# A change to a kernel

A Trainium2 kernel in raw Bass. Each change is traced through the code before it is run; then its result is given, and at the end why.

## The inputs

From the reference program:

~~~python
D_MODEL = 1024
BATCH = 1
SEQ = 512
DEPTH = 2
DEC_BATCH = 1
DEC_SEQ = 64
PAST_LEN = 256
CHUNK = 64
N_MEM = 256
HEAD_DIM = 64
SB_HEADS = 8
SB_WIDTH = SB_HEADS * HEAD_DIM
CONV_WIDTH = 256
CONV_K = 3
HG_HEADS = 4
HG_WIDTH = HG_HEADS * HEAD_DIM
MIX_WIDTH = SB_WIDTH + CONV_WIDTH + HG_WIDTH
MEM_HEADS = 4
MEM_HEAD_DIM = D_MODEL // MEM_HEADS
D_FF = 2816
Q_BLOCK = 128
N_SUBLAYERS = 4
EPS = 1e-6
F_FLOOR = 1e-30
IN_SPLITS = (SB_WIDTH,) * 3 + (CONV_WIDTH,) * 3 + (HG_WIDTH,) * 4
IN_WIDTH = sum(IN_SPLITS)
IN_OFFSETS = tuple(int(o) for o in np.cumsum(IN_SPLITS)[:-1])
kernel_name = "hybrid_stream_sb_conv_hgrn2_step"
_drawn_inputs = setup_inputs
def setup_inputs(seed: int = 0) -> dict:
    key = jax.random.key(seed)
    ks = jax.random.split(key, 32)
    f32 = jnp.float32
    def nrm(k, shape, scale=1.0):
        return jax.random.normal(k, shape, f32) * scale
    def wt(k, shape, fan_in):
        return jax.random.normal(k, shape, f32) * fan_in ** -0.5
    def gain(k, shape):
        return 1.0 + 0.01 * jax.random.normal(k, shape, f32)
    return {
        "x_prompt": nrm(ks[0], (BATCH, SEQ, D_MODEL)),
        "x_sample": nrm(ks[1], (DEC_BATCH, DEC_SEQ, D_MODEL)),
        "mem_prompt": nrm(ks[2], (BATCH, N_MEM, D_MODEL)),
        "cache_sb_k": nrm(ks[3], (DEPTH, DEC_BATCH, PAST_LEN, SB_HEADS, HEAD_DIM)),
        "cache_sb_v": nrm(ks[4], (DEPTH, DEC_BATCH, PAST_LEN, SB_HEADS, HEAD_DIM)),
        "cache_mem_k": nrm(ks[5], (DEPTH, DEC_BATCH, N_MEM, MEM_HEADS, MEM_HEAD_DIM)),
        "cache_mem_v": nrm(ks[6], (DEPTH, DEC_BATCH, N_MEM, MEM_HEADS, MEM_HEAD_DIM)),
        "state_conv": nrm(ks[7], (DEPTH, DEC_BATCH, CONV_K - 1, CONV_WIDTH)),
        "state_hgrn": nrm(ks[8], (DEPTH, DEC_BATCH, HG_HEADS, HEAD_DIM, HEAD_DIM), 0.5),
        "norm_pre": gain(ks[9], (DEPTH, N_SUBLAYERS, D_MODEL)),
        "norm_post": gain(ks[10], (DEPTH, N_SUBLAYERS, D_MODEL)),
        "ffn1_gu": wt(ks[11], (DEPTH, D_MODEL, 2 * D_FF), D_MODEL),
        "ffn1_down": wt(ks[12], (DEPTH, D_FF, D_MODEL), D_FF),
        "w_in": wt(ks[13], (DEPTH, D_MODEL, IN_WIDTH), D_MODEL),
        "conv_w": wt(ks[14], (DEPTH, CONV_K, CONV_WIDTH), CONV_K),
        "hg_lb": nrm(ks[15], (DEPTH, HG_WIDTH), 0.1),
        "hg_norm": gain(ks[16], (DEPTH, HG_WIDTH)),
        "w_out": wt(ks[17], (DEPTH, MIX_WIDTH, D_MODEL), MIX_WIDTH),
        "mem_norm": gain(ks[18], (DEPTH, D_MODEL)),
        "w_mk": wt(ks[19], (DEPTH, D_MODEL, D_MODEL), D_MODEL),
        "w_mv": wt(ks[20], (DEPTH, D_MODEL, D_MODEL), D_MODEL),
        "w_mq": wt(ks[21], (DEPTH, D_MODEL, D_MODEL), D_MODEL),
        "w_mo": wt(ks[22], (DEPTH, D_MODEL, D_MODEL), D_MODEL),
        "ffn2_gu": wt(ks[23], (DEPTH, D_MODEL, 2 * D_FF), D_MODEL),
        "ffn2_down": wt(ks[24], (DEPTH, D_FF, D_MODEL), D_FF),
    }
def setup_inputs(seed=0):
    import zlib
    import numpy as np
    out = dict(_drawn_inputs(seed))
    spreads = {}
    factors = {'norm_post': 3.597, 'hg_norm': 8.0, 'mem_norm': 4.87, 'cache_sb_k': 3.784}
    for name, (base, spread) in spreads.items():
        noise = np.random.default_rng([zlib.crc32(name.encode()), seed]).standard_normal(out[name].shape)
        drawn = base * np.exp(spread * noise) if base else spread * noise
        out[name] = __import__('jax').numpy.asarray(drawn.astype(out[name].dtype))
    for name, factor in factors.items():
        out[name] = (out[name] * factor).astype(out[name].dtype)
    return out
~~~

## The kernel

This version passes the check below. Parts that the changes do not touch are left out, as marked.

~~~python
from contextlib import ExitStack
import concourse.bass as bass
from concourse import mybir
F32 = mybir.dt.float32
F32R = mybir.dt.float32r
BF16 = mybir.dt.bfloat16
U8 = mybir.dt.uint8
ALU = mybir.AluOpType
ACT = mybir.ActivationFunctionType
AX = mybir.AxisListType
P = 128
D = 1024
DEPTH = 2
KD = D // P
SEQ, DEC, PAST, NMEM = 512, 64, 256, 256
T = SEQ + DEC
# ... lines 17 to 20 left out
SBH, HD = 8, 64
NCH = SEQ // P
# ... lines 23 to 27 left out
Q0, B0, HQ0, K0, C0, HF0, H0, HG0, V0, HI0 = 0, 4, 6, 8, 12, 14, 16, 18, 20, 24
IN_PLACE = ([Q0 + i for i in range(4)] + [K0 + i for i in range(4)] + [V0 + i for i in range(4)]
            + [B0, B0 + 1, C0, C0 + 1, H0, H0 + 1, HQ0, HQ0 + 1, HF0, HF0 + 1, HI0, HI0 + 1, HG0, HG0 + 1])
NIN = len(IN_PLACE)
PHASES = [("F1", 2 * KF, KD), ("D1", 2 * KD, KU), ("IN", NIN, KD), ("OUT", KD, KD), ("MK", KD, KD),
          ("MV", KD, KD), ("MQ", KD, KD), ("MO", KD, KD), ("F2", 2 * KF, KD), ("D2", 2 * KD, KU)]
# ... lines 34 to 39 stand in the diff
    return l * UNITS + sum(n for _, n, _ in PHASES[:names.index(phase)])
def tile_base(l, phase):
    names = [p[0] for p in PHASES]
    return l * NT + sum(TILES[n] for n in names[:names.index(phase)])
# ... lines 44 to 49 left out
def hybrid_trunk(nc, i, o):
    ctx = ExitStack()
    with ctx:
        def place(name, shape, dt, words):
            return nc.alloc_sbuf_tensor_at(name, shape, dt, offset=16512 + 4 * words)
        x = place("x", [P, KD, T], F32, 0)
        H = KD * T
        h_hi = place("h_hi", [P, KD, T], F32R, H)
        h_lo = place("h_lo", [P, KD, T], F32R, H + KD * T)
        y = place("y", [P, KD, T], F32, H + KD * T)
        G = H + 2 * KD * T
        a_hi = place("a_hi", [P, KF, T], F32R, G)
        a_lo = place("a_lo", [P, KF, T], F32R, G + KF * T)
        proj = place("proj", [P, NIN, T], F32, G)
# ... lines 64 to 66 left out
        vtok = place("vtok", [P, NCH + 1, 512], F32, g)
        itok = place("itok", [P, NCH + 1, 256], F32, g + 2560)
        kf = place("kf", [P, 2, T], F32, g + 3840)
        ot = place("ot", [P, 2, T], F32, g + 4992)
        kpast = place("kpast", [P, 4, PAST], F32, g + 6144)
        vpast = place("vpast", [P, 2, 512], F32, g + 7168)
        kpast_tok = place("kpast_tok", [P, 2, 512], F32, g + 8192)
        cu = place("cu", [P, 2, T + 4], F32, H)
        ct = place("ct", [P, 2, T], F32, H + 1160)
        ktok = place("ktok", [P, NCH + 1, 512], F32, H + 4608)
        bT = place("bT", [P, 2, T], F32, H)
        hE = place("hE", [P, 2, T], F32, H + 1152)
        hQ = place("hQ", [P, 2, T], F32, H + 2304)
        hK = place("hK", [P, 2, T], F32, H + 3456)
        sacc = place("sacc", [P, NCH * 512 + 256], F32, H + 4608)
        kotok = place("kotok", [P, NCH + 1, 256], F32, H + 6912)
# ... lines 83 to 91 stand in the diff
        mtok = place("mtok", [P, 2, D], F32, G + 9216)
        m_hi = place("m_hi", [P, KD, NMEM], F32R, G + 11264)
        m_lo = place("m_lo", [P, KD, NMEM], F32R, G + 13312)
# ... lines 95 to 98 left out
        pr = [place(f"pr{s}", [P, MH, NMEM], F32, H + 1024 * s) for s in range(2)]
        pT = place("pT", [P, 8, T], F32, H + 2048)
        mvT = place("mvT", [P, KD, NMEM], F32, G + 4608)
        xtok = place("xtok", [P, NCH + 1, D], F32, G)
# ... lines 103 to 121 left out
        identb = place("identb", [P, P], BF16, m0 + 1144)
        negb = place("negb", [P, P], BF16, m0 + 1208)
        ident, ntri, nones, ones, bones = (cst[:, n, :] for n in range(5))
# ... lines 125 to 128 left out
        mss = small[:, 21:23]
        mtk, rtok, ntk = small[:, 34:39], small[:, 39:44], small[:, 44:49]
        ebl = small[:, 24:34]
# ... lines 132 to 142 stand in the diff
        xin_l = sem("x_loaded")
        w_l = [sem(f"w_loaded{s}") for s in range(2)]
        whi_r, wlo_r = sem("w_hi_ready"), sem("w_lo_ready")
        unit_d = sem("unit_products_done")
        tile_e = sem("psum_tile_emptied")
        mkv_e = sem("memory_tile_emptied")
        sq_r, acc_r, ms_r, rs_r, mt_r, y0_r, rt_r, bc_d = (sem(n) for n in ("square_ready", "squares_added", "mean_square_ready",
                                                            "rinv_ready", "mean_squares_by_token", "root_estimated", "root_refined", "rinv_spread"))
        x_r, hi_r, lo_r, y_r = sem("x_ready"), sem("h_hi_ready"), sem("h_lo_ready"), sem("y_scaled")
        xt_d = sem("x_transposed")
        par_d, par_r = sem("gains_transposed"), sem("gains_ready")
        sg_r, ut_r, pr_r, ahi_r, alo_r = (sem(n) for n in ("silu_ready", "up_ready", "inner_ready",
                                                                 "a_hi_ready", "a_lo_ready"))
        dch, ach, pch = sem("vector_step"), sem("scalar_step"), sem("pool_step")
        cache_l, conv_l = sem("caches_loaded"), sem("conv_state_loaded")
        tp_d, tp_e = sem("token_major_done"), sem("token_major_emptied")
        kout_s = sem("k_rows_stored")
        mixst_s = sem("mix_outputs_stored")
        cu_r, cvr, cvhi = sem("conv_input_ready"), sem("conv_ready"), sem("conv_hi_ready")
        sig_r, f_r, ln_r = sem("sigmoids_ready"), sem("forget_ready"), sem("logs_ready")
        e_in, e_r, qk_r = sem("decay_exponent_ready"), sem("decay_ready"), sem("decayed_qk_ready")
        sc_d, sc_e = sem("scores_done"), sem("scores_kept")
        kk_r, kt_d, kt_e = sem("kout_ready"), sem("kout_transposed"), sem("kout_emptied")
        ho_d, ho_e, hs_d, hs_r = sem("hg_out_done"), sem("hg_out_emptied"), sem("hg_state_done"), sem("hg_state_ready")
# ... lines 167 to 175 stand in the diff
            sem(n) for n in ("cache_k_loaded", "cache_v_loaded", "cache_k_transposed", "cache_k_emptied",
                             "k_rows_done", "k_rows_emptied", "mem_k_stored", "mem_v_stored"))
        qx_r = sem("queries_ready")
        xs_d, mx_r, xe_r, pn_r, pt_d, pt_e, xa_d, xahi_r, xalo_r = (
            sem(n) for n in ("x_scores_done", "x_max_ready", "x_exp_ready", "x_probs_ready", "probs_transposed",
                             "probs_emptied", "x_attended", "x_attended_hi", "x_attended_lo"))
        yt_d, yt_e, y_s = sem("y_transposed"), sem("y_emptied"), sem("y_stored")
# ... lines 183 to 188 left out
        halves = lambda ap: ap.rearrange("p (h t) -> p h t", h=2)
        POST = {"D1": 0, "OUT": 1, "MO": 2, "D2": 3}
        NU = DEPTH * UNITS
# ... lines 192 to 204 stand in the diff
            def view(w):
                return w.rearrange("(k p) m -> p k m", p=P)
            def stream(a, n, kt, src):
# ... lines 208 to 218 left out
            for l in range(DEPTH):
                for f, (pu, pd, gu, dn) in enumerate((("F1", "D1", i["ffn1_gu"], i["ffn1_down"]),
# ... lines 221 to 231 left out
        def _(pe):
            mm = nc.tensor.matmul
# ... lines 234 to 254 left out
            def mean_square(n):
# ... lines 256 to 261 left out
                for part in parts:
                    if part is not parts[0]:
                        pe.wait_ge(sq_r, KD * (n + 1))
                    for b in range(NXA):
                        c0 = b * P if b < NCH else T - P
# ... lines 267 to 316 left out
            for l in range(DEPTH):
# ... lines 318 to 336 left out
                for kind in range(3):
                    for b in range(NXA):
                        if n >= 4:
                            pe.wait_ge(tp_e, 17 * l + n - 3)
                        c0 = b * P if b < NCH else SEQ
# ... lines 342 to 356 left out
                for lev in range(LEVELS):
# ... lines 358 to 363 left out
                    for c in range(NXA if lev < LEVELS - 1 else NCH):
                        if n >= 4:
                            pe.wait_ge(sc_e, (5 * LEVELS - 1) * l + n - 3)
                        nt, c0 = rows(c), c * P
# ... lines 368 to 383 left out
                for c in range(NXA):
                    nt, c0 = rows(c), c * P
# ... lines 386 to 391 left out
                    for h in range(4):
                        e, j = 64 * (h % 2), h // 2
                        inter = c > 0
                        m = mm(ob[e:e + 64, j * P:j * P + nt], itok[:, c, h * 64:(h + 1) * 64],
                               sacc[:, c * 512 + (2 * (h % 2) + j) * nt:c * 512 + (2 * (h % 2) + j + 1) * nt], start=True, stop=not inter)
                        if inter:
                            m = mm(ob[e:e + 64, j * P:j * P + nt], st[e:e + 64, j, :], hQ[e:e + 64, j, c0:c0 + nt],
# ... lines 399 to 402 left out
                    for h in range(4):
                        e, j = 64 * (h % 2), h // 2
                        m = mm(sbk[e:e + 64, j * 64:(j + 1) * 64], kotok[0:nt, c, h * 64:(h + 1) * 64],
# ... lines 406 to 408 left out
                for j in range(2):
                    for h in range(2):
                        m = mm(PX[j][:, h, 0:HT], bones, hE[:, j, h * HT:(h + 1) * HT], start=True, stop=True)
                m.then_inc(oms_d, 1)
                pe.wait_ge(hgo_r, l + 1)
# ... lines 414 to 486 stand in the diff
                pn = 4 * l + 1
                pe.wait_ge(avhi_r, NJ * (l + 1))
                pe.wait_ge(avlo_r, NJ * (l + 1))
# ... lines 490 to 496 left out
                for n in range(4):
                    if n >= 2:
                        pe.wait_ge(mlo_r, 4 * l + n - 1)
                    for q in range(2):
                        for b in range(2):
                            m = nc.tensor.transpose(BK[2 + n % 2][:, (2 * q + b) * P:(2 * q + b + 1) * P],
# ... lines 503 to 549 left out
                def x_scores(b):
                    nt, c0 = rows(b), b * P
# ... lines 552 to 575 left out
                for n in range(8):
# ... lines 577 to 579 left out
                    for grp in range(2):
                        v = mv_p if grp == 0 else mv_s
                        c0, nt = (0, SEQ) if grp == 0 else (SEQ, DEC)
# ... lines 583 to 606 left out
        def _(act):
            A = nc.scalar.activation
            chain = [0]
            def link(ins):
                chain[0] += 1
                ins.then_inc(ach, 1)
                act.wait_ge(ach, chain[0])
# ... lines 614 to 622 left out
            def square_to(n, k):
# ... lines 624 to 628 left out
                if c >= 2:
                    n2, k2 = (c - 2) // (KD - 1), (c - 2) % (KD - 1) + 1
# ... lines 631 to 687 left out
            for l in range(DEPTH):
# ... lines 689 to 697 left out
                for n in range(17):
# ... lines 699 to 704 left out
                    else:
                        q = 2 * (n - 15)
                        A(kpast[:, q:q + 2, :], BK[n % 4].rearrange("p (q t) -> p q t", q=2), ACT.Copy).then_inc(tp_e, 1)
# ... lines 708 to 713 left out
                A(kf[:, :, :], hf, ACT.Sigmoid, scale=-1.0).then_inc(sig_r, 1)
                A(bT[:, :, :], hf, ACT.Sigmoid).then_inc(sig_r, 1)
                act.wait_ge(f_r, l + 1)
                A(hE[:, :, :], bT[:, :, :], ACT.Ln).then_inc(ln_r, 1)
                A(hQ[:, :, :], hK[:, :, :], ACT.Ln, scale=1.0 / LN_SPLIT).then_inc(ln_r, 1)
                for lev in range(1, LEVELS + 2):
# ... lines 720 to 723 left out
                    if lev < LEVELS:
                        link(A(hE[:, :, :], hE[:, :, :], ACT.Abs))
                        A(hE[:, :, :], hE[:, :, :], ACT.Exp, scale=-1.0).then_inc(e_r, 1)
                    elif lev == LEVELS:
                        A(hE[:, :, :], bT[:, :, :], ACT.Exp).then_inc(e_r, 1)
                    else:
                        A(hE[:, :, :], hE[:, :, :], ACT.Exp, scale=-1.0).then_inc(e_r, 1)
                for c in range(NXA):
                    act.wait_ge(kt_d, NXA * l + c + 1)
                    A(kotok[0:rows(c), c, :], BK[c % 4][0:rows(c), 0:256], ACT.Copy).then_inc(kt_e, 1)
                for c in range(NXA):
                    act.wait_ge(ho_d, NXA * l + c + 1)
                    A(ot[:, :, c * P:c * P + rows(c)], BK[4 + c % 2][:, 0:256].rearrange("p (j t) -> p j t", j=2)[:, :, 0:rows(c)],
# ... lines 737 to 742 left out
                for j in range(2):
                    A(halves(hQ[:, j, :]), PX[j][:, :, 0:HT], ACT.Sqrt, scale=1.0 / HD, bias=eps).then_inc(ors_r, 1)
                act.wait_ge(kt_d, NXA * (l + 1))
                A(hK[:, :, :], proj[:, HG0:HG0 + 2, :], ACT.Silu).then_inc(ors_r, 1)
# ... lines 747 to 789 stand in the diff
                    else:
# ... lines 791 to 801 stand in the diff
                for b in range(2):
                    A(mk_s[:, 4 * b:4 * b + 4, :].rearrange("p k n -> p (k n)"), mtok[:, b, :], ACT.Square,
                      accum_out=mss[:, b:b + 1]).then_inc(mss_r, 1)
                act.wait_ge(mss_r, 2 * (l + 1))
                A(mss, mss, ACT.Sqrt, scale=1.0 / D, bias=eps).then_inc(mrs_r, 1)
# ... lines 807 to 812 left out
                for n in range(4):
                    act.wait_ge(mt_d, 4 * l + n + 1)
                    for q in range(2):
                        ins = A(m_hi[:, 2 * n + q, :], BK[2 + n % 2][:, q * 256:(q + 1) * 256], ACT.Copy, scale=gmem(l, 2 * n + q))
                    ins.then_inc(mhi_r, 1)
                a = unit_base(l, "MK")
                for m in range(2 * KD):
# ... lines 820 to 823 left out
                    if m < KD:
                        A(mk_p[:, m, :], PL[s][:, 0, 0:NMEM], ACT.Copy).then_inc(mkv_e, 1)
                    else:
                        A(mvT[:, m - KD, :], PL[s][:, 0, 0:NMEM], ACT.Copy).then_inc(mkv_e, 1)
# ... lines 828 to 833 left out
                for n in range(4):
                    act.wait_ge(ck_d, 4 * l + n + 1)
                    A(mk_s[:, 2 * n:2 * n + 2, :], BK[2 + n % 2].rearrange("p (q t) -> p q t", q=2), ACT.Copy).then_inc(ck_e, 1)
                for n in range(8):
                    act.wait_ge(kr_d, 8 * l + n + 1)
                    A((mtok if n < 4 else mv_p)[:, n // 2 % 2, (n % 2) * 512:(n % 2 + 1) * 512], BK[2 + n % 2], ACT.Copy).then_inc(kr_e, 1)
                def x_exp(b):
                    nt, c0 = rows(b), 4 * (b % 2)
                    act.wait_ge(mx_r, NXA * l + b + 1)
                    for h in range(MH):
                        A(pr[b % 2][0:nt, h, :], PL[b % 2][0:nt, h // 2, (h % 2) * NMEM:(h % 2 + 1) * NMEM], ACT.Exp,
                          scale=1.0 / 16.0, bias=mx[0:nt, c0 + h:c0 + h + 1], accum_out=rsum[0:nt, c0 + h:c0 + h + 1]).then_inc(xe_r, 1)
# ... lines 846 to 879 left out
        def _(v):
            TT, TS, STT = nc.vector.tensor_tensor, nc.vector.tensor_scalar, nc.vector.scalar_tensor_tensor
            chain = [0]
            def link(ins):
                chain[0] += 1
                ins.then_inc(dch, 1)
                v.wait_ge(dch, chain[0])
# ... lines 887 to 913 left out
            def ffn(l, pu, pd, pn, f):
                a = unit_base(l, pu)
                def pair(r, words, norm=False):
# ... lines 917 to 928 left out
                    o1 = "p (o t) -> p o t"
# ... lines 930 to 970 left out
            for l in range(DEPTH):
# ... lines 972 to 1013 left out
                for c in range(2):
                    for b in range(NXA):
                        c0, n = b * P, rows(b)
# ... lines 1017 to 1032 left out
                for lev in range(1, LEVELS):
# ... lines 1034 to 1038 left out
                    else:
                        for c in range(2):
                            bb = bT[:, c, 0:SEQ].rearrange("p (n w) -> p n w", w=w)
                            ins = TT(hE[:, c, 0:SEQ].rearrange("p (n w) -> p n w", w=w), bb,
                                     bb[:, :, w // 2 - 1:w // 2].broadcast_to([P, NCH, w]), ALU.subtract)
                            link(ins) if c == 0 else ins.then_inc(e_in, 1)
# ... lines 1045 to 1047 left out
                    TT(hK[:, :, :], k_, hE[:, :, :], ALU.mult).then_inc(qk_r, 1)
# ... lines 1049 to 1056 left out
                for c in range(2):
                    bb = bT[:, c, 0:SEQ].rearrange("p (n w) -> p n w", w=P)
                    link(TT(hE[:, c, 0:SEQ].rearrange("p (n w) -> p n w", w=P), bb, bb[:, :, P - 1:P].broadcast_to([P, NCH, P]), ALU.subtract))
                    ins = TS(hE[:, c, SEQ:T], bT[:, c, SEQ:T], bT[:, c, T - 1:T], None, ALU.subtract)
                    link(ins) if c == 0 else ins.then_inc(e_in, 1)
                v.wait_ge(e_r, ec + LEVELS + 1)
                TT(hK[:, :, :], k_, hE[:, :, :], ALU.mult).then_inc(kk_r, 1)
                v.wait_ge(kk_r, l + 1)
                v.wait_ge(s0_l, 16 * (l + 1))
                for c in range(NXA):
                    v.wait_ge(hs_d, NXA * l + c + 1)
                    sbk = BK[6 + c % 2]
                    if c == 0:
                        nc.vector.tensor_copy(st_p[:, :, :], sbk[:, 0:P].rearrange("p (j t) -> p j t", j=2)).then_inc(hs_r, 1)
                    else:
                        st = st_p if c < NCH else st_s
                        v.wait_ge(ho_d, NXA * l + c + 1)
                        link(STT(st[:, 0, :], st[:, 0, :], ebl[:, c:c + 1], sbk[:, 0:64], ALU.mult, ALU.add))
                        STT(st[:, 1, :], st[:, 1, :], ebl[:, 5 + c:6 + c], sbk[:, 64:128], ALU.mult, ALU.add).then_inc(hs_r, 1)
# ... lines 1076 to 1078 left out
                for c in range(2):
                    link(STT(ot[:, c, :], ot[:, c, :], gh(l, c), hQ[:, c, :], ALU.mult, ALU.mult))
                v.wait_ge(hst_s, 32 * (l + 1))
                TT(ot[:, :, :], ot[:, :, :], hK[:, :, :], ALU.mult).then_inc(hgo_r, 1)
                v.wait_ge(hghi, l + 1)
# ... lines 1084 to 1104 stand in the diff
                        TT(mix_lo[r_, 0:4, SEQ:T], bk[r_, 0:256].rearrange("p (q t) -> p q t", q=4), f32(mix_hi[r_, 0:4, SEQ:T]),
                           ALU.subtract).then_inc(avlo_r, 1)
                    else:
# ... lines 1108 to 1117 stand in the diff
                link(nc.vector.reciprocal(mss, mss))
                for b in range(2):
                    ins = TS(mtok[:, b, :], mtok[:, b, :], mss[:, b:b + 1], None, ALU.mult)
                    link(ins) if b == 0 else ins.then_inc(mn_r, 1)
# ... lines 1122 to 1125 left out
                for n_ in range(4):
                    v.wait_ge(mhi_r, 4 * l + n_ + 1)
                    for q in range(2):
                        k = 2 * n_ + q
                        ins = STT(m_lo[:, k, :], BK[2 + n_ % 2][:, q * 256:(q + 1) * 256], gmem(l, k), f32(m_hi[:, k, :]), ALU.mult, ALU.subtract)
                    ins.then_inc(mlo_r, 1)
# ... lines 1132 to 1140 left out
                for m in range(KD):
# ... lines 1142 to 1144 left out
                    TT(halves(qx[:, m, :]), PL[m % 2][:, :, 0:HT], halves(rinv[:, :]), ALU.mult).then_inc(tile_e, 1)
                def x_max(b):
                    nt, c0 = rows(b), 4 * (b % 2)
# ... lines 1148 to 1150 left out
                    TS(mx[0:nt, c0:c0 + 4], mx[0:nt, c0:c0 + 4], -1.0 / 16.0, None, ALU.mult).then_inc(mx_r, 1)
                def x_norm(b):
                    nt, c0 = rows(b), 4 * (b % 2)
                    v.wait_ge(xe_r, 4 * (NXA * l + b + 1))
                    link(nc.vector.reciprocal(rrec[0:nt, c0:c0 + 4], rsum[0:nt, c0:c0 + 4]))
                    for h in range(MH):
                        TS(pr[b % 2][0:nt, h, :], pr[b % 2][0:nt, h, :], rrec[0:nt, c0 + h:c0 + h + 1], None, ALU.mult).then_inc(pn_r, 1)
# ... lines 1158 to 1184 left out
        def _(pool):
            def add_squares(n):
                for k in range(1, KD - n % 2):
# ... lines 1188 to 1191 left out
                    nc.gpsimd.tensor_tensor(acc[:, :], acc[:, :], sq[:, c % 2, :], ALU.add).then_inc(acc_r, 1)
# ... lines 1193 to 1201 left out
            dma(xtok[:, 0:NCH, :], i["x_prompt"][0].rearrange("(b p) d -> p b d", p=P)).then_inc(xin_l, 16)
            dma(xtok[0:DEC, NCH, :], i["x_sample"][0]).then_inc(xin_l, 16)
            add_squares(0)
            for l in range(DEPTH):
# ... lines 1206 to 1211 left out
                for c in range(2):
                    with nc.allow_non_contiguous_dma(reason="two rows of the convolution's state, feature-major"):
                        dma(cu[:, c, SEQ + 2:SEQ + 4], i["state_conv"][l, 0][:, c * P:(c + 1) * P].rearrange("r p -> p r")).then_inc(conv_l, 16)
                pool.wait_ge(tp_e, 17 * l + NXA)
                dma(o["sb_k_p"][l, 0].rearrange("(b p) h d -> p b (h d)", p=P), ktok[:, 0:NCH, :]).then_inc(kout_s, 16)
                dma(o["sb_k_s"][l, 0].rearrange("p h d -> p (h d)"), ktok[0:DEC, NCH, :]).then_inc(kout_s, 16)
                pool.wait_ge(tp_e, 17 * l + 2 * NXA)
                dma(o["sb_v_p"][l, 0].rearrange("(b p) h d -> p b (h d)", p=P), vtok[:, 0:NCH, :]).then_inc(y_s, 16)
                dma(o["sb_v_s"][l, 0].rearrange("p h d -> p (h d)"), vtok[0:DEC, NCH, :]).then_inc(y_s, 16)
                pool.wait_ge(cu_r, 2 * (l + 1))
                for c in range(2):
                    with nc.allow_non_contiguous_dma(reason="two rows of the convolution's state, feature-major"):
                        dma(o["conv_p"][l, 0][:, c * P:(c + 1) * P].rearrange("r p -> p r"), cu[:, c, SEQ:SEQ + 2]).then_inc(mixst_s, 16)
                        dma(o["conv_s"][l, 0][:, c * P:(c + 1) * P].rearrange("r p -> p r"), cu[:, c, T + 2:T + 4]).then_inc(mixst_s, 16)
                dma(st_s[:, :, :], i["state_hgrn"][l, 0].rearrange("(j e) k v -> (e k) j v", j=2)).then_inc(s0_l, 16)
# ... lines 1227 to 1249 stand in the diff
                pool.wait_ge(y_s, 48 * l + 32)
                dma(mtok[:, :, :], i["mem_prompt"][0].rearrange("(b p) d -> p b d", p=P)).then_inc(mem_l, 16)
                dma(mv_s[:, :, :], i["cache_mem_v"][l, 0].rearrange("(b p) h d -> p b (h d)", p=P)).then_inc(cv_l, 16)
# ... lines 1253 to 1267 left out
            dma(o["y_p"][0].rearrange("(b p) d -> p b d", p=P), xtok[:, 0:NCH, :]).then_inc(y_s, 16)
            dma(o["y_s"][0], xtok[0:DEC, NCH, :]).then_inc(y_s, 16)
# ... lines 1270 to 1290 left out
def kernel(**inputs):
# ... lines 1292 to 1296 left out
    arrays, ins, outs = {}, {}, {}
    given = {name: _np.ascontiguousarray(inputs[name]) for name in _INS}
    given["cf"], given["lm"] = constants()
    for name, a in given.items():
        arrays[f"in_{name}_dram"] = a
        ins[name] = nc.dram_tensor(f"in_{name}_dram", a.shape, _mybir.dt.from_np(a.dtype), kind="ExternalInput").ap()
    for n, (name, shape) in enumerate(_OUTS):
        outs[name] = nc.dram_tensor(f"out_{n}_dram", shape, _mybir.dt.from_np(_np.dtype("float32")), kind="ExternalOutput").ap()
# ... lines 1305 to 1307 left out
~~~

## The check

Each version is built for the chip and then run in the instruction-level simulator with its race detector on. The run must end, and the outputs must be finite and agree with the reference within bounds. A version can fail by a data race, a semaphore race, a deadlock, NaN or inf, wrong values, a read of memory that it has not written, or a refusal by the build. The simulator fills memory that was never written with NaN and refuses most reads of bytes that still belong to an earlier tile. The race detector takes semaphore waits and drains, with what follows from them, as order. Queue order serves between TensorE's matmuls and transposes, except in the row-tile case below; on another engine it does not order a compute instruction's write after an earlier compute instruction's read, whatever the distance. It also counts as data races, when nothing orders them, two engines on one PSUM bank and 32-partition quadrant, reads included; two matmuls from different row tiles of one tiling mode into one bank and quadrant; and two Pool instructions in which different Q7 cores both read or both write the same 16 partitions, the cores being counted from each operand's start partition. A wait on an engine's compute instruction covers its earlier compute instructions. Most reads of SBUF or PSUM bytes last written under another tensor's name are refused, padding included.

## Change 1, to the kernel above

~~~diff
--- before.py
+++ after.py
@@ -34,6 +34,9 @@
 UNITS = sum(n for _, n, _ in PHASES)
 TILES = {"F1": 2 * KF, "D1": KD, "IN": NIN, "OUT": KD, "MK": 0, "MV": 0, "MQ": KD, "MO": KD, "F2": 2 * KF, "D2": KD}
 NT = sum(TILES.values())
+Z_OFF = [0, SEQ, 2 * SEQ, 2 * SEQ - P]
+ZW = 2 * SEQ + 2 * P
+SW = SBH // 2 * DEC
 LEVELS = 8
 def unit_base(l, phase):
     names = [p[0] for p in PHASES]
@@ -83,9 +86,8 @@
         st_p = place("st_p", [P, 2, HD], F32, H + 8192)
         st_s = place("st_s", [P, 2, HD], F32, H + 8320)
         ones_w = place("ones_w", [P, P], F32, H + 8448)
-        at_a = [place(f"at_a{s}", [P, 1536], F32, H + 4608 * s) for s in range(2)]
-        at_s = [place(f"at_s{s}", [P, 1536], F32, H + 4608 * s + 1536) for s in range(2)]
-        at_w = [place(f"at_w{s}", [P, 1536], F32, H + 4608 * s + 3072) for s in range(2)]
+        at_a, at_s, at_w, at_c = ([place(f"at_{n}{s}", [P, w], F32, H + 4480 * s + w0) for s in range(2)]
+                                  for n, w, w0 in (("a", ZW, 0), ("s", ZW, ZW), ("w", ZW, 2 * ZW), ("c", 640, 3 * ZW)))
         qx = place("qx", [P, KD, T], F32, G)
         xo_hi = place("xo_hi", [P, KD, T], F32R, G)
         xo_lo = place("xo_lo", [P, KD, T], F32R, G + 4608)
@@ -132,11 +134,12 @@
         mx = small[:, 49:57]
         rsum = small[:, 57:65]
         rrec = small[:, 65:73]
-        PL = [ctx.enter_context(nc.psum_tensor(f"PL{s}", [P, 2, 512], F32)) for s in range(2)]
-        PX = [ctx.enter_context(nc.psum_tensor(f"PX{s}", [P, 2, 512], F32)) for s in range(2)]
-        BK = [PX[0][:, 0, :], PX[0][:, 1, :], PX[1][:, 0, :], PX[1][:, 1, :],
-              PL[0][:, 0, :], PL[0][:, 1, :], PL[1][:, 0, :], PL[1][:, 1, :]]
-        PAIR = [PX[0], PX[1], PL[0], PL[1]]
+        PS = ctx.enter_context(nc.psum_tensor("PS", [P, 8, 512], F32))
+        BK = [PS[:, n, :] for n in range(8)]
+        PX = [PS[:, 2 * n:2 * n + 2, :] for n in range(2)]
+        PL = [PS[:, 4 + 2 * n:6 + 2 * n, :] for n in range(2)]
+        PAIR = PX + PL
+        SET = [PS[:, 3 * n:3 * n + 3, :].rearrange("p b t -> p (b t)") for n in range(2)]
         def sem(name):
             return ctx.enter_context(nc.semaphore(name))
         cst_l = sem("cst_loaded")
@@ -167,9 +170,9 @@
         s0_l, hst_s = sem("hg_state_loaded"), sem("hg_state_stored")
         osq_r, oms_d, ors_r, hgo_r, hghi = (sem(n) for n in ("o_square_ready", "o_mean_done", "o_root_ready", "o_gated", "o_hi_ready"))
         mixlo_r = sem("mix_lo_ready")
-        z_d, l_r, sp_r, spm_r, r_d, wx_r, wm_r, av_d, avhi_r, avlo_r = (
-            sem(n) for n in ("z_done", "log1p_ready", "softplus_ready", "softplus_masked", "rest_done", "weights_ready",
-                             "weights_masked", "attended", "attended_hi", "attended_lo"))
+        z_d, l_r, sp_r, sum_r, r_d, wx_r, av_d, avhi_r, avlo_r = (
+            sem(n) for n in ("z_done", "log1p_ready", "softplus_ready", "later_tiles_summed", "rest_done", "weights_ready",
+                             "attended", "attended_hi", "attended_lo"))
         mem_l, mss_r, mrs_r, mn_r, mt_d, mhi_r, mlo_r = (
             sem(n) for n in ("mem_loaded", "mem_squares", "mem_root", "mem_normed", "mem_transposed", "m_hi_ready", "m_lo_ready"))
         ck_l, cv_l, ck_d, ck_e, kr_d, kr_e, kr_s, mv_s_sem = (
@@ -192,13 +195,6 @@
         NXA = NCH + 1
         rows = lambda b: P if b < NCH else DEC
         NJ = 2 + SBH
-        tiles_of = lambda job: 3 if job < 2 else NCH
-        Z_BASE = [sum(tiles_of(n) for n in range(job)) for job in range(NJ + 1)]
-        NZT = Z_BASE[NJ]
-        M_END = [sum(1 if n < 2 else NCH for n in range(job + 1)) for job in range(NJ)]
-        NMASK = M_END[-1]
-        SW = SBH // 2 * DEC
-        W_OFF = [0, 512, 896, 1152]
         block = ctx.enter_context(nc.Block())
         @block.sync
         def _(sp):
@@ -414,73 +410,81 @@
                 pe.wait_ge(hs_r, NXA * (l + 1))
                 pe.wait_ge(ho_e, NXA * (l + 1))
                 def scores(job):
-                    bk = BK[4 * (job % 2):4 * (job % 2) + 4]
+                    z = SET[job % 2]
+                    if job >= 2:
+                        pe.wait_ge(wx_r, NJ * l + job - 1)
+                    if job < 2:
+                        e = 64 * job
+                        for j in range(3):
+                            nk = P if j < 2 else DEC
+                            for h in range(job, SBH, 2):
+                                ks = (kpast[e:e + 64, h // 2, j * P:(j + 1) * P] if j < 2
+                                      else proj[e:e + 64, K0 + h // 2, SEQ:T])
+                                c0 = j * SW + h // 2 * DEC
+                                mm(z[0:nk, c0:c0 + DEC], ks, proj[e:e + 64, Q0 + h // 2, SEQ:T],
+                                   start=(h == job and j != 1), stop=True, skip_group_check=True)
+                        for q in range(SBH // 2):
+                            m = mm(z[0:DEC, 2 * SW + q * DEC:2 * SW + (q + 1) * DEC], identb[e:e + 64, e:e + 64], negb[e:e + 64, e:e + 64],
+                                   start=False, stop=True, skip_group_check=True)
+                    else:
+                        h = job - 2
+                        e = 64 * (h % 2)
+                        for j in range(NCH):
+                            mm(z[:, Z_OFF[j]:Z_OFF[j] + SEQ - j * P], proj[e:e + 64, K0 + h // 2, j * P:(j + 1) * P],
+                               proj[e:e + 64, Q0 + h // 2, j * P:SEQ], start=(j < 3), stop=True, skip_group_check=True)
+                        for j in range(NCH):
+                            m = mm(z[:, Z_OFF[j]:Z_OFF[j] + P], identb[:, :], negb[:, :], start=False, stop=True, skip_group_check=True)
+                    m.then_inc(z_d, 1)
+                def rest(job):
+                    z, s, c = SET[job % 2], at_s[job % 2], at_c[job % 2]
+                    pe.wait_ge(sp_r, NJ * l + job + 1)
+                    if job < 2:
+                        for j in range(3):
+                            nk = P if j < 2 else DEC
+                            mm(z[0:nk, j * SW:(j + 1) * SW], ntri[0:nk, 0:nk], s[0:nk, j * SW:(j + 1) * SW], start=False, stop=True,
+                               skip_group_check=True)
+                            for j2 in range(j + 1, 3):
+                                n2 = P if j2 < 2 else DEC
+                                m = mm(z[0:nk, j * SW:(j + 1) * SW], nones[0:n2, 0:nk], s[0:n2, j2 * SW:(j2 + 1) * SW], start=False,
+                                       stop=True, skip_group_check=True)
+                    else:
+                        for j in range(NCH):
+                            c0, n_ = Z_OFF[j], SEQ - j * P
+                            mm(z[:, c0:c0 + n_], ntri, s[:, c0:c0 + n_], start=False, stop=True, skip_group_check=True)
+                        pe.wait_ge(sum_r, SBH * l + job - 1)
+                        for j, later in ((2, s[:, Z_OFF[3]:Z_OFF[3] + P]), (1, c[:, 0:256]), (0, c[:, 256:640])):
+                            m = mm(z[:, Z_OFF[j] + P:Z_OFF[j] + SEQ - j * P], nones, later, start=False, stop=True, skip_group_check=True)
+                    m.then_inc(r_d, 1)
+                def attend(job):
+                    bk, w = BK[6 + job % 2], at_w[job % 2]
+                    pe.wait_ge(wx_r, NJ * l + job + 1)
                     if job >= 2:
                         pe.wait_ge(avhi_r, NJ * l + job - 1)
                         pe.wait_ge(avlo_r, NJ * l + job - 1)
-                    if job < 2:
-                        for j in range(3):
-                            nk = P if j < 2 else DEC
-                            for h in range(job, SBH, 2):
-                                e = 64 * (h % 2)
-                                ks = (kpast[e:e + 64, h // 2, j * P:(j + 1) * P] if j < 2
-                                      else proj[e:e + 64, K0 + h // 2, SEQ:T])
-                                m = mm(bk[j][0:nk, h // 2 * DEC:(h // 2 + 1) * DEC], ks, proj[e:e + 64, Q0 + h // 2, SEQ:T],
-                                       start=(h == job), stop=True, skip_group_check=True)
-                            m.then_inc(z_d, 1)
-                    else:
-                        h = job - 2
-                        e = 64 * (h % 2)
-                        for j in range(NCH):
-                            m = mm(bk[j][:, 0:SEQ - j * P], proj[e:e + 64, K0 + h // 2, j * P:(j + 1) * P],
-                                   proj[e:e + 64, Q0 + h // 2, j * P:SEQ], start=True, stop=True, skip_group_check=True)
-                            m.then_inc(z_d, 1)
-                def rest(job):
-                    bk = BK[4 * (job % 2):4 * (job % 2) + 4]
-                    s = at_s[job % 2]
-                    pe.wait_ge(spm_r, NMASK * l + M_END[job])
-                    nj = tiles_of(job)
-                    for j in reversed(range(nj)):
-                        if job < 2:
-                            nk = P if j < 2 else DEC
-                            m = mm(bk[j][0:nk, 0:SW], ntri[0:nk, 0:nk], s[0:nk, j * 512:j * 512 + SW], start=False, stop=True,
-                                   skip_group_check=True)
-                            for j2 in range(j + 1, 3):
-                                n2 = P if j2 < 2 else DEC
-                                m = mm(bk[j][0:nk, 0:SW], nones[0:n2, 0:nk], s[0:n2, j2 * 512:j2 * 512 + SW], start=False,
-                                       stop=True, skip_group_check=True)
-                        else:
-                            m = mm(bk[j][:, 0:SEQ - j * P], ntri, s[:, W_OFF[j]:W_OFF[j] + SEQ - j * P], start=False,
-                                   stop=True, skip_group_check=True)
-                            for j2 in range(j + 1, nj):
-                                m = mm(bk[j][:, (j2 - j) * P:SEQ - j * P], nones, s[:, W_OFF[j2]:W_OFF[j2] + SEQ - j2 * P],
-                                       start=False, stop=True, skip_group_check=True)
-                        m.then_inc(r_d, 1)
-                def attend(job):
-                    bk = BK[4 * (job % 2) + 3]
-                    w = at_w[job % 2]
-                    pe.wait_ge(wm_r, NMASK * l + M_END[job])
                     if job < 2:
                         for h in range(job, SBH, 2):
                             e = 64 * (h % 2)
                             for j in range(3):
                                 nk = P if j < 2 else DEC
                                 vv = (vpast[:, j, h * 64:(h + 1) * 64] if j < 2 else vtok[0:DEC, NCH, h * 64:(h + 1) * 64])
-                                m = mm(bk[e:e + 64, (h // 2) * 64:(h // 2 + 1) * 64], vv,
-                                       w[0:nk, j * 512 + h // 2 * DEC:j * 512 + (h // 2 + 1) * DEC], start=(j == 0), stop=(j == 2))
+                                c0 = j * SW + h // 2 * DEC
+                                m = mm(bk[e:e + 64, (h // 2) * 64:(h // 2 + 1) * 64], vv, w[0:nk, c0:c0 + DEC],
+                                       start=(j == 0), stop=(j == 2))
                     else:
                         h = job - 2
                         e = 64 * (h % 2)
                         for j in range(NCH):
                             m = mm(bk[e:e + 64, j * P:SEQ], vtok[:, j, h * 64:(h + 1) * 64],
-                                   w[:, W_OFF[j]:W_OFF[j] + SEQ - j * P], start=(j == 0), stop=(j == NCH - 1),
+                                   w[:, Z_OFF[j]:Z_OFF[j] + SEQ - j * P], start=(j == 0), stop=(j == NCH - 1),
                                    skip_group_check=True)
                     m.then_inc(av_d, 1)
                 scores(0)
                 scores(1)
-                for job in range(NJ):
-                    rest(job)
-                    attend(job)
+                for job in range(NJ + 1):
+                    if job < NJ:
+                        rest(job)
+                    if job:
+                        attend(job - 1)
                     if job + 2 < NJ:
                         scores(job + 2)
                 a, t = unit_base(l, "OUT"), tile_base(l, "OUT")
@@ -747,43 +751,30 @@
                 act.wait_ge(hgo_r, l + 1)
                 A(mix_hi[:, 6:8, :], ot[:, :, :], ACT.Copy).then_inc(hghi, 1)
                 def front(job):
-                    bk = BK[4 * (job % 2):4 * (job % 2) + 4]
-                    a_ = at_a[job % 2]
-                    zb = NZT * l + Z_BASE[job]
-                    if job < 2:
+                    z, a_ = SET[job % 2], at_a[job % 2]
+                    act.wait_ge(z_d, NJ * l + job + 1)
+                    if job == 0:
                         act.wait_ge(hgo_r, l + 1)
                         act.wait_ge(hghi, l + 1)
                         act.wait_ge(mixlo_r, 4 * (l + 1))
-                        for j in range(3):
-                            act.wait_ge(z_d, zb + j + 1)
-                            nk = P if j < 2 else DEC
-                            link(A(a_[0:nk, j * 512:j * 512 + SW], bk[j][0:nk, 0:SW], ACT.Abs))
-                        full = a_[:, 0:1024].rearrange("p (j n) -> p j n", j=2)[:, :, 0:SW]
-                        own = a_[0:DEC, 1024:1024 + SW]
-                        link(A(full, full, ACT.Exp, scale=-1.0))
-                        link(A(own, own, ACT.Exp, scale=-1.0))
-                        A(full, full, ACT.Ln, bias=1.0).then_inc(l_r, 1)
-                        A(own, own, ACT.Ln, bias=1.0).then_inc(l_r, 1)
-                    else:
-                        for j in range(NCH):
-                            act.wait_ge(z_d, zb + j + 1)
-                            link(A(a_[:, W_OFF[j]:W_OFF[j] + SEQ - j * P], bk[j][:, 0:SEQ - j * P], ACT.Abs))
-                        link(A(a_[:, 0:1280], a_[:, 0:1280], ACT.Exp, scale=-1.0))
-                        A(a_[:, 0:1280], a_[:, 0:1280], ACT.Ln, bias=1.0).then_inc(l_r, 2)
+                    for r_, c0, c1 in ((P, 0, 2 * SW), (DEC, 2 * SW, 3 * SW)) if job < 2 else ((P, 0, ZW),):
+                        part = a_[0:r_, c0:c1]
+                        link(A(part, z[0:r_, c0:c1], ACT.Abs))
+                        link(A(part, part, ACT.Exp, scale=-1.0))
+                        ins = A(part, part, ACT.Ln, bias=1.0)
+                    ins.then_inc(l_r, 1)
                 def back(job):
-                    bk = BK[4 * (job % 2):4 * (job % 2) + 4]
-                    w = at_w[job % 2]
-                    rb = NZT * l + Z_BASE[job]
-                    nj = tiles_of(job)
-                    for n, j in enumerate(reversed(range(nj))):
-                        act.wait_ge(r_d, rb + n + 1)
-                        if job < 2:
-                            nk = P if j < 2 else DEC
-                            A(w[0:nk, j * 512:j * 512 + SW], bk[j][0:nk, 0:SW], ACT.Exp).then_inc(wx_r, 1)
-                        else:
-                            A(w[:, W_OFF[j]:W_OFF[j] + SEQ - j * P], bk[j][:, 0:SEQ - j * P], ACT.Exp).then_inc(wx_r, 1)
+                    z, w = SET[job % 2], at_w[job % 2]
+                    act.wait_ge(r_d, NJ * l + job + 1)
+                    if job >= 2:
+                        act.wait_ge(av_d, NJ * l + job - 1)
+                    if job < 2:
+                        A(w[:, 0:2 * SW], z[:, 0:2 * SW], ACT.Exp)
+                        A(w[0:DEC, 2 * SW:3 * SW], z[0:DEC, 2 * SW:3 * SW], ACT.Exp).then_inc(wx_r, 1)
+                    else:
+                        A(w[:, :], z[:, 0:ZW], ACT.Exp).then_inc(wx_r, 1)
                 def evac(job):
-                    bk = BK[4 * (job % 2) + 3]
+                    bk = BK[6 + job % 2]
                     act.wait_ge(av_d, NJ * l + job + 1)
                     if job < 2:
                         A(mix_hi[64 * job:64 * job + 64, 0:4, SEQ:T], bk[64 * job:64 * job + 64, 0:256].rearrange("p (q t) -> p q t", q=4), ACT.Copy).then_inc(avhi_r, 1)
@@ -791,11 +782,14 @@
                         e, p_ = 64 * (job % 2), (job - 2) // 2
                         A(mix_hi[e:e + 64, p_, 0:SEQ], bk[e:e + 64, :], ACT.Copy).then_inc(avhi_r, 1)
                 front(0)
-                for job in range(NJ):
-                    if job + 1 < NJ:
-                        front(job + 1)
-                    back(job)
-                    evac(job)
+                front(1)
+                for job in range(NJ + 1):
+                    if job < NJ:
+                        back(job)
+                    if job:
+                        evac(job - 1)
+                    if job + 2 < NJ:
+                        front(job + 2)
                 a = unit_base(l, "OUT")
                 pn = 4 * l + 1
                 act.wait_ge(mem_l, 16 * (l + 1))
@@ -1084,21 +1078,24 @@
                 for c in range(2):
                     TT(mix_lo[:, 6 + c, :], ot[:, c, :], f32(mix_hi[:, 6 + c, :]), ALU.subtract).then_inc(mixlo_r, 1)
                 def softplus(job):
-                    bk = BK[4 * (job % 2):4 * (job % 2) + 4]
-                    a_, s_ = at_a[job % 2], at_s[job % 2]
-                    v.wait_ge(l_r, 2 * NJ * l + 2 * job + 2)
+                    z, a_, s_, c_ = SET[job % 2], at_a[job % 2], at_s[job % 2], at_c[job % 2]
+                    v.wait_ge(l_r, NJ * l + job + 1)
                     if job >= 2:
-                        v.wait_ge(wx_r, NZT * l + Z_BASE[job - 1])
-                    for j in range(tiles_of(job)):
-                        if job < 2:
-                            nk = P if j < 2 else DEC
-                            STT(s_[0:nk, j * 512:j * 512 + SW], bk[j][0:nk, 0:SW], 0.0, a_[0:nk, j * 512:j * 512 + SW],
-                                ALU.max, ALU.add).then_inc(sp_r, 1)
-                        else:
-                            c0, n_ = W_OFF[j], SEQ - j * P
-                            STT(s_[:, c0:c0 + n_], bk[j][:, 0:n_], 0.0, a_[:, c0:c0 + n_], ALU.max, ALU.add).then_inc(sp_r, 1)
+                        v.wait_ge(r_d, NJ * l + job - 1)
+                    if job < 2:
+                        STT(s_[:, 0:2 * SW], z[:, 0:2 * SW], 0.0, a_[:, 0:2 * SW], ALU.max, ALU.add)
+                        own = slice(2 * SW, 3 * SW)
+                        STT(s_[0:DEC, own], z[0:DEC, own], 0.0, a_[0:DEC, own], ALU.max, ALU.add).then_inc(sp_r, 1)
+                        return
+                    STT(s_[:, :], z[:, 0:ZW], 0.0, a_[:, :], ALU.max, ALU.add).then_inc(sp_r, 1)
+                    v.wait_ge(sp_r, NJ * l + job + 1)
+                    o1, o2, o3 = Z_OFF[1], Z_OFF[2], Z_OFF[3]
+                    nc.vector.tensor_copy(c_[:, 0:P], s_[:, o2:o2 + P])
+                    nc.vector.tensor_copy(c_[:, 256:384], s_[:, o1:o1 + P])
+                    link(TT(c_[:, P:256], s_[:, o2 + P:o2 + 256], s_[:, o3:o3 + P], ALU.add))
+                    TT(c_[:, 384:640], s_[:, o1 + P:o1 + 384], c_[:, 0:256], ALU.add).then_inc(sum_r, 1)
                 def evac(job):
-                    bk = BK[4 * (job % 2) + 3]
+                    bk = BK[6 + job % 2]
                     v.wait_ge(avhi_r, NJ * l + job + 1)
                     if job < 2:
                         r_ = slice(64 * job, 64 * job + 64)
@@ -1108,10 +1105,12 @@
                         e, p_ = 64 * (job % 2), (job - 2) // 2
                         TT(mix_lo[e:e + 64, p_, 0:SEQ], bk[e:e + 64, :], f32(mix_hi[e:e + 64, p_, 0:SEQ]), ALU.subtract).then_inc(avlo_r, 1)
                 softplus(0)
-                for job in range(NJ):
-                    if job + 1 < NJ:
-                        softplus(job + 1)
-                    evac(job)
+                softplus(1)
+                for job in range(NJ + 1):
+                    if job:
+                        evac(job - 1)
+                    if job + 2 < NJ:
+                        softplus(job + 2)
                 pn = 4 * l + 1
                 a = unit_base(l, "OUT")
                 v.wait_ge(mrs_r, l + 1)
@@ -1227,23 +1226,6 @@
                 pool.wait_ge(hs_r, NXA * (l + 1))
                 dma(o["hg_p"][l, 0].rearrange("(j e) k v -> (e k) j v", j=2), st_p[:, :, :]).then_inc(hst_s, 16)
                 dma(o["hg_s"][l, 0].rearrange("(j e) k v -> (e k) j v", j=2), st_s[:, :, :]).then_inc(hst_s, 16)
-                def mask(buf, job, done):
-                    if job < 2:
-                        ap = buf[0:DEC, 1024:1024 + SW].rearrange("p (h t) -> p h t", t=DEC)
-                        nc.gpsimd.affine_select(out=ap, in_=ap, compare_op=ALU.is_gt, fill=0.0, base=0,
-                                                pattern=[[0, SBH // 2], [1, DEC]], channel_multiplier=-1).then_inc(done, 1)
-                        return
-                    for c in W_OFF:
-                        nc.gpsimd.affine_select(out=buf[:, c:c + P], in_=buf[:, c:c + P], compare_op=ALU.is_gt, fill=0.0,
-                                                base=0, pattern=[[1, P]], channel_multiplier=-1).then_inc(done, 1)
-                for job in range(NJ):
-                    pool.wait_ge(sp_r, NZT * l + Z_BASE[job + 1])
-                    mask(at_s[job % 2], job, spm_r)
-                    if job:
-                        pool.wait_ge(wx_r, NZT * l + Z_BASE[job])
-                        mask(at_w[(job - 1) % 2], job - 1, wm_r)
-                pool.wait_ge(wx_r, NZT * (l + 1))
-                mask(at_w[1], NJ - 1, wm_r)
                 pool.wait_ge(avlo_r, NJ * (l + 1))
                 pool.wait_ge(avhi_r, NJ * (l + 1))
                 pool.wait_ge(mixlo_r, 4 * (l + 1))
~~~

### Trace

1. Hunks in order.
- Constants: `Z_OFF = [0, 512, 1024, 896]`, `ZW = 1280`, `SW = 256`.
- SBUF: `at_a/at_s/at_w` become 1280 words each, `at_c` (640 words) is new, stride 4480 from H.
- PSUM: one tensor `PS` of 8 banks. `SET[0]` = banks 0-2, `SET[1]` = banks 3-5, and attention output goes to `BK[6 + job % 2]`.
- Semaphores: `spm_r` and `wm_r` go, `sum_r` comes.
- Per-tile counts (`Z_BASE`, `M_END`, `W_OFF`) go.
- PE: `scores` masks through `identb`/`negb`; `rest` uses `at_c`; the `attend` loop lags by one job.
- ACT: `front`, `back`, `evac` now work one job at a time.
- DVE: `softplus` is one wide STT plus the `c_` sums.
- Pool: the `affine_select` masks are removed.

2. Does the SBUF layout collide? Set 0 has a 0-1280, s 1280-2560, w 2560-3840, c 3840-4480. Set 1 has a 4480-5760, s 5760-7040, w 7040-8320, c 8320-8960, below 9216.
- `at_a1` now covers the tail of `hK` (3456-4608). Its last reader is the DVE multiply carrying `hgo_r`. `front(0)` waits `act.wait_ge(hgo_r, l + 1)` and `front(1)` follows on ACT, so this is ordered.
- `at_w1` covers `st_p`, and `at_c1` covers `st_s` and `ones_w`. The state stores are covered by `v.wait_ge(hst_s, 32 * (l + 1))` before `hgo_r`. The users of `ones_w` are in left-out lines.

3. Do matmul outputs stay in one bank? The prompt tiles are [0,512), [512,896), [1024,1280) and [896,1024). They lie in banks 0, 1, 2 and 1 of the set. The later sums land on [1152,1280), [640,896) and [128,512), also one bank each. The wide ACT and DVE reads span three banks; the Trainium skill's advanced-details page allows a single instruction to read several PSUM banks.

4. Do the start flags keep partial data?
- Prompt: j=1 starts bank 1. j=3 has `start=(j < 3)` False and meets cleared bits, so it overwrites. The mask matmul then adds.
- Sample: j=0 of the first head starts bank 0, and j=1 writes columns 256-511 with the bits clear. j=2 starts bank 1 on rows 0-63. Other heads meet cleared bits.
- The row tile is `e = 64 * job` for both scores and mask in the sample jobs. Prompt masks use K=128, another tiling mode.
The flags hold.

5. Does masking by `negb` replace both selects? A large negative z gives |z| large, exp 0, ln 0 and max 0, so softplus is 0; the weight exp is also 0. The values in `identb`/`negb` and their writer stand in left-out lines, and the names predate the change.

6. Are the sums right? Key tile 0, query 3 needs s1+s2+s3. `c_[:, 384:640]` is s1's queries 2,3 plus `c_[:, 0:256]`, whose upper half is s2+s3. Query 1 takes `c_[:, 256:384]` = s1. All 640 columns are written. `link` on the middle TT also covers both copies, and `sum_r` reaches `SBH * l + job - 1`, which is 1 for job 2 and 8 for job 9.

7. Loops by hand at l=0.
- PE: scores 0, scores 1, rest 0, scores 2 (`wx_r`>=1), rest 1, attend 0, scores 3 (`wx_r`>=2).
- ACT: front 0, front 1, back 0 (`r_d`>=1), front 2 (`z_d`>=3), back 1, evac 0, front 3.
- DVE: softplus 0, 1, 2 (`l_r`>=3, `r_d`>=1), evac 0, softplus 3.
- Middle trip, job 5: rest 5 needs `sp_r`>=6 from softplus 5, issued in DVE trip 3. attend 4 needs `avhi_r`/`avlo_r`>=3, from evac 2.
- Last: attend 9 at trip 10, then both evacs.
No cycle appears.

8. Does each increment sit on the last instruction of its group?
- `scores`: both branches end in `m = mm(...)`. Fine.
- `attend`: fine.
- `rest`, prompt: the closing loop assigns `m`. Fine.
- `rest`, job < 2: the first statement of each trip is a bare `mm(z[0:nk, j * SW:(j + 1) * SW], ntri[0:nk, 0:nk], ...)`. Only the inner `for j2 in range(j + 1, 3)` assigns `m`.
 - j=0: ntri on columns 0-255, then m for j2=1 and j2=2.
 - j=1: ntri on 256-511, then m for j2=2.
 - j=2: ntri on rows 0-63, columns 512-767. `range(3, 3)` is empty, so `m` is not reassigned.
So `m.then_inc(r_d, 1)` attaches to the j=1, j2=2 matmul, one before the last. The removed code assigned `m` at the ntri matmul too.

9. Does anything else order that last matmul before its consumers? `back(0)` waits `r_d`>=1 and nothing newer from PE. It then issues `A(w[:, 0:2 * SW], ...)` and `A(w[0:DEC, 2 * SW:3 * SW], z[0:DEC, 2 * SW:3 * SW], ACT.Exp)`. The second reads `PS` bank 1, rows 0-63, columns 512-767, the bytes the unsignalled matmul accumulates into. A wait covers earlier PE instructions, not a later one. The first Exp gives time but no order. The PSUM page says two engines on one bank and quadrant at once raise `PSUM_COLLISION`, and that the increment must sit on the producing matmul. `back(1)` has the same gap on bank 4.

10. A second consequence: `softplus(2)` waits `r_d`>=1 and then rewrites `at_s0` columns 0-1279. The uncovered matmul reads `at_s0[0:64, 512:768]`. Its other wait, `l_r`>=3, comes through `front(2)`, which waits `z_d`>=3. `scores(2)` issues after that matmul, so PE completion covers it there. The SBUF side closes through `z_d`; the read in step 9 has no such path, since `back(0)` precedes `front(2)`.

11. Remaining checks. `at_w` reuse is held by `av_d`>=job-1, `at_a` reuse by `back(job-2)` through `r_d` and `sp_r`, and banks 6/7 by `avhi_r` and `avlo_r`. Pool's removed masks leave no wait on `spm_r` or `wm_r`. OUT's waits on `avhi_r`/`avlo_r` cover `back(9)`.

12. Weighing: the missing order between the last sample-job matmul of `rest` and the ACT Exp exists on every schedule, in both layers, at jobs 0 and 1. If the Exp ran early the values would also be wrong, but the detector should meet the unordered pair first. No deadlock, space or operand fault was found. The forecast is a data race on PSUM bank 1, between PE's write and ACT's read.

Verdict before the run: it fails with a data race (chance of passing: 4 in 100).

### Result

The version failed with a data race.

~~~text
PsumBankConflict: PSUM bank conflict (core 0): Activation READ(PS) and the earlier PE WRITE(PS) both use PSUM bank 1, partitions 0-31, and nothing orders them: the earlier instruction is PE instruction #4815 and engine Activation is only synchronized with PE instructions through #4814.
Prior Instruction I-2683 :  PE Matmult out=[dt.float32@PS_set+512:[[4096, 64], [1, 256]]] in=[dt.float32@at_s0_79_set+512:[[1280, 64], [1, 256]], dt.float32@cst_112_set+128:[[640, 64], [1, 64]]] start_tensor_calc=False stop_tensor_calc=True tile_size=(64, 64) tile_position=(0, 0) 
Current Instruction I-12113 : ACT Activation out=[dt.float32@at_w0_81_set+512:[[1280, 64], [1, 256]]] in=[dt.float32@PS_set+512:[[4096, 64], [1, 256]], 0, 1, 0] func=ActivationFunctionType.Exp  update:S[weights_ready]++1
~~~

## Trying a fix

Step 9 found this fault. PE `#4815` is the closing `ntri` matmul of `rest(0)` at j=2, columns 512-767 of `PS`; the Activation `Exp` that increments `weights_ready` is covered only through `#4814`, where `r_d` sits. The signal has to move to `#4815`.

~~~diff
--- before.py
+++ after.py
@@ -442,5 +442,5 @@
                         for j in range(3):
                             nk = P if j < 2 else DEC
-                            mm(z[0:nk, j * SW:(j + 1) * SW], ntri[0:nk, 0:nk], s[0:nk, j * SW:(j + 1) * SW], start=False, stop=True,
+                            m = mm(z[0:nk, j * SW:(j + 1) * SW], ntri[0:nk, 0:nk], s[0:nk, j * SW:(j + 1) * SW], start=False, stop=True,
                                skip_group_check=True)
                             for j2 in range(j + 1, 3):
~~~

With `m` assigned at the `ntri` matmul, j=2 leaves it on the last matmul of both sample jobs, so `r_d` orders all of `rest` before `back`. The increment count stays one per job, and no storage or wait changes. The remaining risk is a fault later in the run that this race hid, such as the contents of `negb` in left-out lines; the printed order for later jobs recounts cleanly, so a pass is likely. Chance of passing: 88 in 100.

The patched version passed the check.

The passing run confirms that moving `r_d` to the last matmul of `rest` is enough for this check; the patched version was not run on a chip. The one-line patch cures the fault: the increment now sits on the last of the matmuls whose results `back` reads. It adds no wait and keeps every part of the change. The same line mends job 1, and the other printed groups already signal on their last instruction.

## Why change 1 failed

A wait on an engine's compute instruction covers that instruction and the engine's earlier compute instructions, never a later one. The check states this, and the Trainium skill's PSUM page asks that the increment sit on the producing matmul and that semaphores guard PSUM by bank and quadrant. Before the change each tile had its own `r_d` increment, and `m` was assigned at the ntri matmul too, so an empty inner loop still signalled the right instruction.

On a chip the order is missing too, and an overlap would raise `PSUM_COLLISION`. The first Exp over 512 columns stands between, which is not an order, and whether the two would overlap was not run.

The trace in hindsight. Steps 8 and 9 decided it: the first ran j=2 by hand and found the inner loop empty, the second followed the unsignalled matmul to its reader. Step 10 holds as well: `front(2)` waits `z_d` >= 3, and `scores(2)` is issued after the uncovered matmul, so the rewrite of `at_s0` is ordered. Two places rested on left-out lines: the contents of `identb`/`negb` in step 5 and the users of `ones_w` in step 2. The patched version's pass settles both for the simulator, along with the start flags, the `at_c` sums and the loop order.

To carry over. When several completion increments are merged into one `m.then_inc` after nested loops, run the last outer trip by hand and check that `m` names the last instruction whose work the waiters need, or a later one of the same engine, above all where the inner loop is empty.
